# Per-map row maxima and earlier last-block scores in the differential attention loop, across the tensor, scalar and vector engine programs

A Trainium2 kernel in raw Bass, reviewed for correctness before it was run.

## The reference

~~~python
import math
import jax, jax.numpy as jnp
from jax import lax
import numpy as np
D_MODEL = 1024
BATCH = 1
SEQ = 1024
DEPTH = 1
CHUNK = 64
Q_BLOCK = 128
A_HEADS = 8
A_HEAD_DIM = 64
B_Q_HEADS = 16
B_KV_HEADS = 2
B_GROUP = B_Q_HEADS // B_KV_HEADS
B_HEAD_DIM = 64
WINDOW = 128
WINDOW_CHUNKS = WINDOW // CHUNK
NUM_BUCKETS = 32
MAX_DISTANCE = 128
TOTAL_HEADS = A_HEADS + B_Q_HEADS
D_FF = 4 * D_MODEL
DEEPNORM_ALPHA = (2 * DEPTH) ** 0.25
DEEPNORM_BETA = (8 * DEPTH) ** -0.25
LN_EPS = 1e-5
NEG_INF = -1e30
A_QK_WIDTH = A_HEADS * 2 * A_HEAD_DIM
A_V_WIDTH = A_HEADS * 2 * A_HEAD_DIM
B_Q_WIDTH = B_Q_HEADS * B_HEAD_DIM
B_KV_WIDTH = B_KV_HEADS * B_HEAD_DIM
IN_WIDTH = 2 * A_QK_WIDTH + A_V_WIDTH + B_Q_WIDTH + 2 * B_KV_WIDTH + 2 * D_MODEL
kernel_name = 'hybrid_diffattn_swa_sink_gated_deepnorm'
def _split_points():
    sizes = (A_QK_WIDTH, A_QK_WIDTH, A_V_WIDTH, B_Q_WIDTH, B_KV_WIDTH, B_KV_WIDTH, D_MODEL, D_MODEL)
    pts, acc = [], 0
    for s in sizes[:-1]:
        acc += s
        pts.append(acc)
    return pts
def layer_norm(x, g, b):
    xf = x.astype(jnp.float32)
    mu = jnp.mean(xf, axis=-1, keepdims=True)
    var = jnp.mean(jnp.square(xf - mu), axis=-1, keepdims=True)
    y = (xf - mu) * lax.rsqrt(var + LN_EPS) * g.astype(jnp.float32) + b.astype(jnp.float32)
    return y.astype(x.dtype)
def t5_bucket(rel):
    half = NUM_BUCKETS // 2
    max_exact = half // 2
    sign = jnp.where(rel > 0, half, 0)
    n = jnp.abs(rel)
    nf = jnp.maximum(n, 1).astype(jnp.float32)
    large = max_exact + (jnp.log(nf / max_exact) / math.log(MAX_DISTANCE / max_exact) * (half - max_exact)).astype(jnp.int32)
    large = jnp.minimum(large, half - 1)
    return sign + jnp.where(n < max_exact, n, large)
def diff_attention(q, k, v, bias_table, lam, subln_g, lambda_init):
    bsz, s_len = q.shape[0], q.shape[1]
    nblk = s_len // Q_BLOCK
    scale = A_HEAD_DIM ** -0.5
    kpos = jnp.arange(s_len)
    kchunk = kpos // CHUNK
    vf = v.astype(jnp.float32)
    tbl = bias_table.astype(jnp.float32)
    def block(i):
        qb = lax.dynamic_slice_in_dim(q, i * Q_BLOCK, Q_BLOCK, axis=1)
        qpos = i * Q_BLOCK + jnp.arange(Q_BLOCK)
        bias = jnp.transpose(tbl[t5_bucket(kpos[None, :] - qpos[:, None])], (2, 0, 1))
        mask = kchunk[None, :] <= (qpos // CHUNK)[:, None]
        s = jnp.einsum('bqhmd,bkhmd->bhmqk', qb, k).astype(jnp.float32) * scale + bias[None, :, None]
        s = jnp.where(mask, s, NEG_INF)
        p = jax.nn.softmax(s, axis=-1)
        attn = p[:, :, 0] - lam * p[:, :, 1]
        return jnp.einsum('bhqk,bkhe->bqhe', attn, vf)
    o = lax.map(block, jnp.arange(nblk))
    o = jnp.moveaxis(o, 0, 1).reshape(bsz, s_len, A_HEADS, 2 * A_HEAD_DIM)
    o = o * lax.rsqrt(jnp.mean(jnp.square(o), axis=-1, keepdims=True) + LN_EPS) * subln_g.astype(jnp.float32)
    o = o * (1.0 - lambda_init)
    return o.reshape(bsz, s_len, A_HEADS * 2 * A_HEAD_DIM).astype(q.dtype)
def window_attention(q, k, v, bias_table, sinks):
    bsz, s_len = q.shape[0], q.shape[1]
    nblk = s_len // Q_BLOCK
    scale = B_HEAD_DIM ** -0.5
    def band(t):
        tp = jnp.pad(t, ((0, 0), (Q_BLOCK, 0), (0, 0), (0, 0)))
        tb = tp.reshape(bsz, nblk + 1, Q_BLOCK, B_KV_HEADS, B_HEAD_DIM)
        return jnp.concatenate([tb[:, :-1], tb[:, 1:]], axis=2)
    kb, vb = band(k), band(v)
    qb = q.reshape(bsz, nblk, Q_BLOCK, B_KV_HEADS, B_GROUP, B_HEAD_DIM)
    qi = jnp.arange(Q_BLOCK)
    kj = jnp.arange(2 * Q_BLOCK) - Q_BLOCK
    bias = bias_table.astype(jnp.float32)[t5_bucket(kj[None, :] - qi[:, None])]
    bias = bias.reshape(Q_BLOCK, 2 * Q_BLOCK, B_KV_HEADS, B_GROUP).transpose(2, 3, 0, 1)
    qc = qi // CHUNK
    kc = jnp.floor_divide(kj, CHUNK)
    local = (kc[None, :] <= qc[:, None]) & (qc[:, None] - kc[None, :] < WINDOW_CHUNKS)
    valid = (jnp.arange(nblk)[:, None] * Q_BLOCK + kj[None, :]) >= 0
    mask = local[None] & valid[:, None, :]
    s = jnp.einsum('bnqgrd,bnkgd->bngrqk', qb, kb).astype(jnp.float32) * scale + bias
    s = jnp.where(mask[None, :, None, None], s, NEG_INF)
    sink = sinks.astype(jnp.float32).reshape(B_KV_HEADS, B_GROUP)[None, None, :, :, None, None]
    m = jnp.maximum(jnp.max(s, axis=-1, keepdims=True), sink)
    e = jnp.exp(s - m)
    p = e / (jnp.sum(e, axis=-1, keepdims=True) + jnp.exp(sink - m))
    o = jnp.einsum('bngrqk,bnkgd->bnqgrd', p, vb.astype(jnp.float32))
    return o.reshape(bsz, s_len, B_Q_WIDTH).astype(q.dtype)
def setup_inputs(seed: int = 0) -> dict:
    key = jax.random.key(seed)
    ks = jax.random.split(key, 24)
    nrm = jax.random.normal
    f_in = D_MODEL ** -0.5
    col_scale = jnp.concatenate([
        jnp.ones((2 * A_QK_WIDTH,)), jnp.full((A_V_WIDTH,), DEEPNORM_BETA),
        jnp.ones((B_Q_WIDTH + B_KV_WIDTH,)), jnp.full((B_KV_WIDTH,), DEEPNORM_BETA),
        jnp.ones((2 * D_MODEL,))]) * f_in
    return {
        'x': nrm(ks[0], (BATCH, SEQ, D_MODEL)),
        'ln_in_g': 1.0 + 0.02 * nrm(ks[1], (D_MODEL,)),
        'ln_in_b': 0.02 * nrm(ks[2], (D_MODEL,)),
        'rel_bias': 0.5 * nrm(ks[3], (NUM_BUCKETS, TOTAL_HEADS)),
        'w_in': nrm(ks[4], (DEPTH, D_MODEL, IN_WIDTH)) * col_scale,
        'lambda_q1': 0.1 * nrm(ks[5], (DEPTH, A_HEAD_DIM)),
        'lambda_k1': 0.1 * nrm(ks[6], (DEPTH, A_HEAD_DIM)),
        'lambda_q2': 0.1 * nrm(ks[7], (DEPTH, A_HEAD_DIM)),
        'lambda_k2': 0.1 * nrm(ks[8], (DEPTH, A_HEAD_DIM)),
        'subln_g': 1.0 + 0.02 * nrm(ks[9], (DEPTH, 2 * A_HEAD_DIM)),
        'sinks': 0.5 * nrm(ks[10], (DEPTH, B_Q_HEADS)),
        'w_branch_a': nrm(ks[11], (DEPTH, A_V_WIDTH, D_MODEL)) * (DEEPNORM_BETA * A_V_WIDTH ** -0.5),
        'w_branch_b': nrm(ks[12], (DEPTH, B_Q_WIDTH, D_MODEL)) * (DEEPNORM_BETA * B_Q_WIDTH ** -0.5),
        'w_out': nrm(ks[13], (DEPTH, D_MODEL, D_MODEL)) * (DEEPNORM_BETA * f_in),
        'ln1_g': 1.0 + 0.02 * nrm(ks[14], (DEPTH, D_MODEL)),
        'ln1_b': 0.02 * nrm(ks[15], (DEPTH, D_MODEL)),
        'w_ff1': nrm(ks[16], (DEPTH, D_MODEL, D_FF)) * (DEEPNORM_BETA * f_in),
        'w_ff2': nrm(ks[17], (DEPTH, D_FF, D_MODEL)) * (DEEPNORM_BETA * D_FF ** -0.5),
        'ln2_g': 1.0 + 0.02 * nrm(ks[18], (DEPTH, D_MODEL)),
        'ln2_b': 0.02 * nrm(ks[19], (DEPTH, D_MODEL)),
    }
def reference(x, ln_in_g, ln_in_b, rel_bias, w_in, lambda_q1, lambda_k1, lambda_q2, lambda_k2, subln_g, sinks, w_branch_a, w_branch_b, w_out, ln1_g, ln1_b, w_ff1, w_ff2, ln2_g, ln2_b):
    bsz, s_len, _ = x.shape
    pts = _split_points()
    h = layer_norm(x, ln_in_g, ln_in_b)
    for l in range(DEPTH):
        lambda_init = 0.8 - 0.6 * math.exp(-0.3 * l)
        proj = h @ w_in[l]
        qa, ka, va, qb, kb, vb, ga, gb = jnp.split(proj, pts, axis=-1)
        lam = (jnp.exp(jnp.sum(lambda_q1[l].astype(jnp.float32) * lambda_k1[l].astype(jnp.float32)))
               - jnp.exp(jnp.sum(lambda_q2[l].astype(jnp.float32) * lambda_k2[l].astype(jnp.float32)))
               + lambda_init)
        ya = diff_attention(
            qa.reshape(bsz, s_len, A_HEADS, 2, A_HEAD_DIM),
            ka.reshape(bsz, s_len, A_HEADS, 2, A_HEAD_DIM),
            va.reshape(bsz, s_len, A_HEADS, 2 * A_HEAD_DIM),
            rel_bias[:, :A_HEADS], lam, subln_g[l], lambda_init)
        yb = window_attention(
            qb.reshape(bsz, s_len, B_KV_HEADS, B_GROUP, B_HEAD_DIM),
            kb.reshape(bsz, s_len, B_KV_HEADS, B_HEAD_DIM),
            vb.reshape(bsz, s_len, B_KV_HEADS, B_HEAD_DIM),
            rel_bias[:, A_HEADS:], sinks[l])
        merged = jax.nn.sigmoid(ga) * (ya @ w_branch_a[l]) + jax.nn.sigmoid(gb) * (yb @ w_branch_b[l])
        h = layer_norm(DEEPNORM_ALPHA * h + merged @ w_out[l], ln1_g[l], ln1_b[l])
        u = jnp.square(jax.nn.relu(h @ w_ff1[l]))
        h = layer_norm(DEEPNORM_ALPHA * h + u @ w_ff2[l], ln2_g[l], ln2_b[l])
    return h
_drawn_inputs = setup_inputs
def setup_inputs(seed=0):
    import zlib
    import numpy as np
    out = dict(_drawn_inputs(seed))
    spreads = {}
    factors = {'lambda_q1': 200.0,
     'lambda_k1': 5.041,
     'lambda_q2': 7.362,
     'lambda_k2': 8.0,
     'subln_g': 26.971,
     'sinks': 200.0,
     'w_branch_b': 14.882,
     'ln1_g': 7.881,
     'ln1_b': 7.885,
     'ln2_g': 24.738,
     'ln2_b': 24.024}
    for name, (base, spread) in spreads.items():
        noise = np.random.default_rng([zlib.crc32(name.encode()), seed]).standard_normal(out[name].shape)
        drawn = base * np.exp(spread * noise) if base else spread * noise
        out[name] = __import__('jax').numpy.asarray(drawn.astype(out[name].dtype))
    for name, factor in factors.items():
        out[name] = (out[name] * factor).astype(out[name].dtype)
    return out
~~~

## The kernel before

This version passed the check below.

Parts that the change does not touch are left out, as marked.

~~~python
import math
from contextlib import ExitStack
import numpy as np
import concourse.bass as bass
from concourse import mybir
F32 = mybir.dt.float32
F32R = mybir.dt.float32r
ALU = mybir.AluOpType
ACT = mybir.ActivationFunctionType
P = 128
SEQ = 1024
DM = 1024
KT = DM // P
NT = SEQ // P
HALF = 512
CHUNK = 64
HD = 64
A_HEADS = 8
B_HEADS = 16
B_PAIRS = B_HEADS // 2
BUCKETS = 32
D_FF = 4 * DM
FF_STEPS = D_FF // (2 * P)
ALPHA = 2.0 ** 0.25
EPS = 1e-5
MASKED = -1e30
LAMBDA_INIT = 0.2
SCALE = HD ** -0.5
LINE = 384
NEAR = 255
Q_A, K_A, V_A, Q_B, K_B, V_B, G_A, G_B = 0, 1024, 2048, 3072, 4096, 4224, 4352, 5376
TILES = ([(k, h) for h in range(A_HEADS) for k in ("qa", "ka", "va")]
# ... lines 33 to 35 left out
TILE = {t: n for n, t in enumerate(TILES)}
FF0 = TILE[("ff", 0)]
FREED_BY_ACT = ("va", "vb", "ga", "gb")
WO_POOL = (2, 4, 6)
WO_ORDER = (0, 1, 2, 4, 5, 3, 6, 7)
ROWS_DVE = 6
B_STEPS = B_PAIRS // 2 * NT
FIRST = 3
ORDER = [(_n, _half) for _half in range(2) for _n in range(FIRST)]
# ... lines 45 to 51 left out
POS = {o: g for g, o in enumerate(ORDER)}
LAST = [max(POS[(_n, 0)], POS[(_n, 1)]) for _n in range(len(TILES))]
B_GROUP = POS[(TILE[("qb", 0)], 1)]
# ... lines 55 to 58 left out
MLP_FREED = freed(False, 2 * FF0 - 1)
BATCHES = []
# ... lines 61 to 72 left out
BATCH = {b: n for n, b in enumerate(BATCHES)}
SCORES = [("a", h, i, m, c) for h in range(A_HEADS) for i in range(NT) for c in range(1 + i // 4) for m in range(2)]
SCORES += [("b", s // NT, s % NT, m, 0) for s in range(B_STEPS) for m in range(2)]
SCORE = {s: n for n, s in enumerate(SCORES)}
def probs_count(n):
    return sum(1 + m % NT // 4 for m in range(n))
HALVES = [1, 1, 2, 2, 1, 2, 2, 1]
FF_ORDER = [(0, 0), (0, 1), (1, 1), (1, 0)]
U_SLOT = [0, 2, 3, 5]
PRODUCTS, QUARTER = 7, 4
PER_STEP = PRODUCTS * QUARTER
RING0 = 2 * NT
FAST = FF_STEPS - 2
TAIL0 = RING0 + PER_STEP * FAST
TAIL = [4, 5, 6, 7, 0, 1, 2, 3]
U_TAIL = {(n, half): b for b, (n, half) in zip((0, 1, 2, 3, 4, 5, 6, 11), [(n + t, half) for n in (0, 2) for t, half in FF_ORDER])}
W2_TAIL = [7, 12, 9, 14]
def program(nc, x, ln_in_g, ln_in_b, rel_bias, w_in, lambda_q1, lambda_k1, lambda_q2, lambda_k2, subln_g, sinks,
            w_branch_a, w_branch_b, w_out, ln1_g, ln1_b, w_ff1, w_ff2, ln2_g, ln2_b, bucket_onehot, identity, out):
    x_spill = nc.dram_tensor("x_spill", (SEQ, DM), F32, kind="Internal").ap()
    o_spill = nc.dram_tensor("o_spill", (SEQ, DM), F32, kind="Internal").ap()
    mix_spill = nc.dram_tensor("mix_spill", (KT, P, SEQ), F32, kind="Internal").ap()
    bias_line = nc.dram_tensor("bias_line", (A_HEADS + B_HEADS, LINE), F32, kind="Internal").ap()
    bias_rows = nc.dram_tensor("bias_rows", (A_HEADS + B_HEADS, P, LINE), F32, kind="Internal").ap()
    with ExitStack() as ctx:
        def sb(name, shape, dt=F32):
            return ctx.enter_context(nc.sbuf_tensor(name, shape, dt))
        def sem(name):
            return ctx.enter_context(nc.semaphore(name))
# ... lines 102 to 117 left out
        ROWS = (slice(0, HD), slice(HD, P))
# ... lines 119 to 177 left out
        banks = [ctx.enter_context(nc.psum_tensor(f"bank{i}", [P, HALF], F32)) for i in range(8)]
        GEMM, SC, TR, PV = banks[0:2], banks[2:5], banks[5:7], banks[7]
        RING = [banks[2], banks[3], banks[4], banks[7]]
# ... lines 181 to 332 left out
        def _(sp):
# ... lines 334 to 364 left out
            def load_bias_a(h):
                if h >= 2:
                    sp.wait_ge(scores_read, SCORE[("a", h - 1, 0, 0, 0)])
                sp.dma_start(bias_a[:, h % 2, SEQ - 2 * P:SEQ], skewed(h, -P, 2 * P)).then_inc(bias_loaded[h % 2], 16)
            def load_residual(t):
                sp.wait_ge(merged_lo, 2 * (t + 1))
                sp.dma_start(res[:, t, :], x_spill[t * P:(t + 1) * P, :]).then_inc(res_loaded[t], 16)
            def load_bias_b(g):
# ... lines 373 to 376 left out
                if g >= 2:
                    sp.wait_ge(scores_read, SCORE[("b", g - 1, 0, 0, 0)])
                for j in range(2):
                    for m in range(2):
                        sp.dma_start(bias_b[g % 2][:, j, m, :], skewed(A_HEADS + 2 * g + j + 8 * m, -CHUNK, 192)).then_inc(bias_b_loaded[g % 2], 16)
            for n in range(2, FF0):
# ... lines 383 to 417 left out
                if kind == "ma" and i == 0:
                    sp.wait_ge(scores_read, SCORE[("b", B_STEPS // NT - 1, NT - 1, 1, 0)] + 1)
                    constants(ln_in_loaded, (ln_in[0], row(ln_in_g)), (ln_in[1], row(ln_in_b)))
                if kind == "ma" and i == KT - 1:
# ... lines 422 to 439 left out
            def load_w2(s, row):
                if row == 0:
                    sp.wait_ge(ring_done, s * PER_STEP + (RING0 - PER_STEP + 2 * QUARTER) if not isinstance(s, int) or s else RING0)
                else:
                    sp.wait_ge(ring_done, s * PER_STEP + RING0)
# ... lines 445 to 491 left out
        def _(pe):
# ... lines 493 to 518 left out
            def scores(units, pieces):
                if units[1] >= 3:
                    pe.wait_ge(scores_read, units[1] - 2)
                for queries, keys, at in pieces:
                    for left, right in ((0, 0), (0, 1), (1, 0)):
                        for m in range(2):
                            rows = slice(m * HD, (m + 1) * HD)
                            mm = pe.matmul(SC[units[m] % 3][:, at:at + keys.stop - keys.start], queries[left][rows],
                                           k_b[right][rows, keys], start=not (left or right), stop=left == 1)
                            if left == 1 and at == pieces[-1][2]:
                                mm.then_inc(scores_done, 1)
# ... lines 530 to 548 left out
                    turn_tokens(n + 4)
            group(1, 0)
            for n in (KT, KT + 1):
                turn_tokens(n)
            for kt in range(0, KT, 2):
                group(2, 0, range(kt, kt + 2))
                turn_tokens(KT + 2 + kt // 2)
            for kt in range(KT):
                pe.wait_ge(h_lo, KT + kt + 1)
                group(0, 1, [kt])
                if kt < 2:
                    turn_tokens(KT + 6 + kt)
            for n in (1, 2):
                group(n, 1)
            pe.wait_ge(line_sb_done, 1)
            def attend_a(h, i):
                n = h * NT + i
                pe.wait_ge(tr_lo, max(BATCH[("pa", h, i, i // 4)], BATCH[("va", h, 1)]) + 1)
                if n:
                    pe.wait_ge(pv_read, n)
                for t in range(i + 1):
                    pe.matmul(PV[:, 0:2 * P], pT[i % 2][0][:, t, :], v_a[:, t, :, :], start=t == 0, stop=False)
                    mm = pe.matmul(PV[:, 0:P], pT[i % 2][1][:, t, :], v_a[:, t, 0, :], start=False, stop=t == i)
                mm.then_inc(pv_done, 1)
            for h in range(A_HEADS):
                at = 0
                for i in range(NT):
                    if i == 0:
                        pe.wait_ge(freed_dve, freed(False, LAST[TILE[("ka", h)]]))
                        pe.wait_ge(q_doubled, h + 1)
                    def block_a(c):
                        keys = slice(c * HALF, min((c + 1) * HALF, (i + 1) * P))
                        for m in range(2):
                            unit = SCORE[("a", h, i, m, c)]
                            if unit >= 3:
                                pe.wait_ge(scores_read, unit - 2)
                            for part in range(2):
                                mm = pe.matmul(SC[unit % 3][:, 0:keys.stop - keys.start], q_a[h % 2][m][part][:, i * P:(i + 1) * P],
                                               k_a[h % 2][m][:, keys], start=part == 0, stop=part == 1)
                            mm.then_inc(scores_done, 1)
                    block_a(0)
                    step = h * NT + i
                    for piece in range(HALVES[i]):
                        group(*ORDER[6 * (h + 1) + at // 2], range(at % 2 * 4, at % 2 * 4 + 4))
                        at += 1
                        if piece == 0:
                            if i >= 4:
                                block_a(1)
                            if step >= 1:
                                for b in range(1 + (step - 1) % NT // 4):
                                    pe.wait_ge(probs_ready, probs_count(step - 1) + b + 1)
                                    transposes(("pa", (step - 1) // NT, (step - 1) % NT, b))
                            if step >= 2:
                                attend_a((step - 2) // NT, (step - 2) % NT)
                            if i == 1:
                                pe.wait_ge(freed_act, freed(True, LAST[TILE[("va", h)]]))
                                for b in range(2):
                                    transposes(("va", h, b))
            def group_b(piece):
                group(*ORDER[B_GROUP + piece // 2], range(piece % 2 * 4, piece % 2 * 4 + 4))
            def scores_b(s):
                g, i = s // NT, s % NT
                half, at = i // 4, i % 4 * P
                if i % 4 == 0:
                    pe.wait_ge(freed_dve, freed(False, POS[(TILE[("qb", 2 * g + 1)], half)]))
                scores([SCORE[("b", g, i, m, 0)] for m in range(2)],
                       [([t[:, half, j, at:at + P] for t in q_b], slice(i * P - CHUNK if i else 0, (i + 1) * P), j * 192 + (0 if i else CHUNK))
                        for j in range(2)])
            def transposes_b(s):
                pe.wait_ge(pb_scaled, s + 1)
                for b in range(2 if s % NT else 1):
                    transposes(("pb", s, b))
            def attend_b(s):
                i = s % NT
                pe.wait_ge(tr_lo, BATCH[("pb", s, 1 if i else 0)] + 1)
                if s == 0:
                    pe.wait_ge(v_zero, 4)
                    pe.wait_ge(pv_read, A_HEADS * NT)
# ... lines 627 to 661 left out
            for kind in ("b", "a"):
                for c in range(KT):
# ... lines 664 to 667 left out
                    for half in range(2):
                        if kind == "a" or c >= 2:
                            group(TILE[("g" + kind, c)], half)
                if kind == "a":
# ... lines 672 to 714 left out
            def result(s):
                for i in range(PRODUCTS):
                    pe.wait_ge(w2_lo, s * PRODUCTS + (i + 1))
                    pe.wait_ge(u_lo, s * PRODUCTS + (i + 1))
                    for t in range(QUARTER):
                        j = i * QUARTER + t
                        if j in (6, 7):
                            pe.wait_ge(freed_dve, s * 4 + (MLP_FREED + j - 3))
                        pe.wait_ge(ring_read, s * PER_STEP + (RING0 + max(j - 7, 0)))
                        three(RING8[j % 8][:, :], [a[:, i, t * P:(t + 1) * P] for a in u],
                              [a[:, i, :] for a in w2], True, True).then_inc(ring_done, 1)
            def last_result():
                pe.wait_ge(w2_lo, FAST * PRODUCTS + 8)
                for g in range(2 * NT):
                    t, half = TAIL[g // 2], g % 2
                    if g % NT == 0:
                        pe.wait_ge(u_lo, FAST * PRODUCTS + 7 + g // NT)
                    pe.wait_ge(ring_read, TAIL0 + max(g - 5, 0))
                    for n in range(4):
                        mm = three(RING8[g % 6][:, :], [a[:, U_TAIL[n, t // 4], t % 4 * P:(t % 4 + 1) * P] for a in y_block],
# ... lines 735 to 753 left out
        def _(act):
# ... lines 755 to 833 left out
            group_hi(0, 0)
            normed(NT - 1)
            split_weights(2)
            for n in range(KT, 2 * KT):
                tokens_hi(n)
                if n in (KT + 1, KT + 6):
                    group_hi(1 + (n - KT) // 6, 0)
            act.wait_ge(lam_dve, 1)
            act.activation(lam_e[:, 2:4], lam_e[:, 0:2], ACT.Exp).then_inc(lam_act, 1)
            group_hi(0, 1)
            group_hi(1, 1)
            split_weights(FIRST)
            group_hi(2, 1)
            def store_rows(n):
                h, i = n // NT, n % NT
                act.wait_ge(o_scaled, n + 1)
                act.dma_start(o_spill[i * P:(i + 1) * P, h * P:(h + 1) * P], o_rows[:, n % 4, :]).then_inc(o_stored[n % 4], 16)
            def out_rows(n, h, i):
                act.wait_ge(pv_read, n + 1)
                act.wait_ge(inv_ready, n + 1)
                if n >= 4:
                    act.wait_ge(o_stored[n % 4], 16 * (n // 4))
                act.activation(o_rows[:, n % 4, :], o_sum[:, n % 2, 0:P], ACT.Copy, scale=inv[:, i % 4, 0:1]).then_inc(o_scaled, 1)
                if n >= 1:
                    act.wait_ge(sq_done, n)
                act.activation(unused[:, :], o_sum[:, n % 2, 0:P], ACT.Square, scale=inv[:, i % 4, 0:1],
                               accum_out=sq_sum[:, i, h:h + 1]).then_inc(sq_done, 1)
                if n >= 1:
                    store_rows(n - 1)
            def exp_a(h, i):
                act.wait_ge(max_ready, h * NT + i + 1)
                for m in range(2):
                    e = act.activation(s_a[:, i % 2, m, 0:(i + 1) * P], s_a[:, i % 2, m, 0:(i + 1) * P], ACT.Exp,
                                       bias=neg_max[:, i % 2, m:m + 1], accum_out=sums[:, i % 2, m:m + 1])
                e.then_inc(exp_done, 1)
            double_queries(0)
            act.wait_ge(spilled, 16 * NT)
            for h in range(A_HEADS):
                at = 0
                for i in range(NT):
                    step = h * NT + i
                    if i < 4:
                        exp_a(h, i)
                    for piece in range(HALVES[i]):
                        done = ORDER[6 * (h + 1) + at // 2] if at % 2 else None
                        if done and i != 1:
                            group_hi(*done)
                        at += 1
                        if piece == 0:
                            if step >= 1:
                                for b in range(1 + (step - 1) % NT // 4):
                                    batch_hi(("pa", (step - 1) // NT, (step - 1) % NT, b))
                            if i >= 4:
                                exp_a(h, i)
                            if i == 1:
                                for b in range(2):
                                    batch_hi(("va", h, b))
                                group_hi(*done)
                    if step >= 2:
                        out_rows(step - 2, (step - 2) // NT, (step - 2) % NT)
                    if i == 5 and h < A_HEADS - 1:
                        double_queries(h + 1)
                    splits_at = (1, 4, 5) if h == A_HEADS - 1 else (1, 4, 6)
                    if i in splits_at:
                        split_weights(3 * (h + 1) + splits_at.index(i) + 1)
            def yb_high(c, rows_read):
                act.wait_ge(scores_done, SCORE[("b", rows_read // NT, rows_read % NT, 1, 0)] + 1)
                act.wait_ge(ob_read, (c // 2 + 1) * NT)
                act.activation(y[0][:, c, :], res[:, c, :], ACT.Copy).then_inc(yb_hi, 1)
            def gate_raw(n, half):
                act.wait_ge(gemm_done, POS[(n, half)] + 1)
                act.activation(res[:, TILES[n][1], half * HALF:(half + 1) * HALF], GEMM[POS[(n, half)] % 2][:, :], ACT.Copy).then_inc(freed_act, 1)
            def o_rows_b(s):
                g, i = s // NT, s % NT
                act.wait_ge(pv_done, A_HEADS * NT + s + 1)
                act.activation(res[:, 2 * g:2 * g + 2, i * P:(i + 1) * P], PV[:, 0:2 * P].rearrange("p (j q) -> p j q", j=2), ACT.Copy).then_inc(ob_read, 1)
            def probs_hi(s):
                for b in range(2 if s % NT else 1):
                    batch_hi(("pb", s, b))
            for s in range(B_STEPS):
                slot, first = s % 2, 0 if s % NT else CHUNK
                act.wait_ge(max_ready, A_HEADS * NT + s + 1)
                act.wait_ge(sink_set, s + 1)
                for c in range(4):
                    e = act.activation(s_b[:, slot, c, first:193], s_b[:, slot, c, first:193], ACT.Exp,
                                       bias=neg_max4[:, slot, c:c + 1], accum_out=sums4[:, slot, c:c + 1])
                e.then_inc(exp_done, 1)
                if s == 0:
                    for b in range(2):
                        batch_hi(("pa", A_HEADS - 1, NT - 1, b))
                    out_rows(A_HEADS * NT - 2, A_HEADS - 1, NT - 2)
                if s == 1 or s % 2 == 0 and 2 <= s < B_STEPS - 4:
                    group_hi(*ORDER[B_GROUP + s // 2])
                if s == 1:
                    out_rows(A_HEADS * NT - 1, A_HEADS - 1, NT - 1)
                    store_rows(A_HEADS * NT - 1)
                    act.wait_ge(v_zero, 2)
                    for b in range(2):
                        batch_hi(("vb", 0, b))
                if s >= B_STEPS - 2:
                    act.wait_ge(yb_lo, 1)
                    gate_raw(TILE[("gb", 0)], s - (B_STEPS - 2))
                if s >= 1:
                    probs_hi(s - 1)
                if s >= 2:
                    o_rows_b(s - 2)
                if s % NT in (1, 3):
                    split_weights(TILE[("qb", 0)] + s // NT * 2 + s % NT // 2 + 2)
                if s == B_STEPS - 4:
                    yb_high(0, B_STEPS - 5)
            yb_high(1, B_STEPS - 1)
            split_weights(TILE[("gb", 2)])
# ... lines 946 to 958 left out
            for kind in ("b", "a"):
                for c in range(KT):
# ... lines 961 to 975 left out
                    for half in range(2):
                        if kind == "a" or c >= 2:
                            group_hi(TILE[("g" + kind, c)], half)
                if kind == "b":
# ... lines 980 to 1059 left out
        def _(pool):
# ... lines 1061 to 1099 left out
            set_sink(1)
            pool.wait_ge(scores_read, SCORE[("b", 0, 0, 0, 0)])
            for part in range(2):
                pool.memset(v_side[part].bitcast(F32), 0.0).then_inc(v_zero, 1)
            for s in range(B_STEPS):
# ... lines 1105 to 1110 left out
                if s % NT:
                    pool.tensor_tensor(p_b[:, slot, HALF:768].rearrange("p (c k) -> p c k", c=4), s_b[:, slot, :, 0:CHUNK],
                                       inv4[:, slot, :].unsqueeze(2).broadcast_to([P, 4, CHUNK]), ALU.mult)
                pool.tensor_tensor(p_b[:, slot, 0:HALF].rearrange("p (c k) -> p c k", c=4), s_b[:, slot, :, CHUNK:192],
                                   inv4[:, slot, :].unsqueeze(2).broadcast_to([P, 4, P]), ALU.mult).then_inc(pb_scaled, 1)
                if s == 0:
                    pool.wait_ge(pv_done, A_HEADS * NT)
# ... lines 1118 to 1131 left out
            for t in range(ROWS_DVE, NT):
                pool.wait_ge(res_loaded[t], 16)
                for at in range(0, DM, HALF):
                    ins = pool.tensor_tensor(res[:, t, at:at + HALF], res[:, t, at:at + HALF], ln_in[0][:, at:at + HALF], ALU.mult)
                ins.then_inc(h_gained[1], 1)
                pool.wait_ge(h_gained[1], t - ROWS_DVE + 1)
# ... lines 1138 to 1184 left out
        def _(dve):
            ticks = [0]
            def link(ins):
                ticks[0] += 1
                ins.then_inc(dve_chain, 1)
                dve.wait_ge(dve_chain, ticks[0])
            def batch_lo(batch, scale=None):
                dve.wait_ge(tr_hi, BATCH[batch] + 1)
                for (dst, src), (hi, _) in zip(batch_views(batch, 1), batch_views(batch, 0)):
                    if scale is None:
                        ins = dve.tensor_tensor(dst, src, hi.bitcast(F32), ALU.subtract)
                    else:
                        ins = dve.scalar_tensor_tensor(dst, src, scale, hi.bitcast(F32), ALU.mult, ALU.subtract)
                ins.then_inc(tr_lo, 1)
            def qk_lo(n, half):
# ... lines 1200 to 1213 left out
                for hi, lo, src in pieces:
                    ins = dve.scalar_tensor_tensor(lo, src, 1.0 if kind in ("ka", "kb") else SCALE, hi.bitcast(F32), ALU.mult, ALU.subtract)
                ins.then_inc(freed_dve, 1)
            def moments(n, t):
                s = n % 4
                for half in range(2):
                    ins = dve.bn_stats(stats[:, 6 * half:6 * half + 6], res[:, t, half * HALF:(half + 1) * HALF])
                link(ins)
                link(dve.bn_aggr(mean_var[:, 2 * s:2 * s + 2], stats))
                dve.tensor_scalar(neg_mean[:, s:s + 1], mean_var[:, 2 * s:2 * s + 1], -1.0, None, ALU.mult).then_inc(var_ready, 1)
            def scales(t):
                s = t % 4
                dve.wait_ge(std_done, t + 1)
                link(dve.reciprocal(rstd[:, s:s + 1], std[:, s:s + 1]))
                dve.wait_ge(var_ready, t + 1)
                dve.tensor_tensor(neg_mean[:, s:s + 1], neg_mean[:, s:s + 1], rstd[:, s:s + 1], ALU.mult).then_inc(rstd_ready, 1)
            def tokens_full(n):
                kt = n % KT
# ... lines 1232 to 1234 left out
                dve.tensor_scalar(h_full[:, n % 4, :], TR[n % 2][:, :], gb_cols[:, kt:kt + 1], gb_cols[:, KT + kt:KT + kt + 1],
                                  ALU.mult, ALU.add).then_inc(h_full_done, 1)
            def centre_row(n, t, gain, dst):
                s = n % 4
                link(dve.tensor_tensor(stats[:, 2:3], stats[:, 0:1], stats[:, 1:2], ALU.add))
                dve.tensor_scalar(neg_mean[:, s:s + 1], stats[:, 2:3], -1.0 / DM, None, ALU.mult).then_inc(mean_ready, 1)
                dve.wait_ge(mean_ready, n - NT + 1)
                dve.scalar_tensor_tensor(dst, res[:, t, :], neg_mean[:, s:s + 1], gain, ALU.add, ALU.mult).then_inc(ln_gain, 1)
            def finish_row(n, t, src, shift):
                s = n % 4
                dve.wait_ge(std_done, n + 1)
                link(dve.reciprocal(rstd[:, s:s + 1], std[:, s:s + 1]))
                dve.wait_ge(ln_gain, n - NT + 1)
                dve.scalar_tensor_tensor(res[:, t, :], src, rstd[:, s:s + 1], shift, ALU.mult, ALU.add).then_inc(ln_done, 1)
            def row_and_sum(t, half, bank):
                cols = slice(half * HALF, (half + 1) * HALF)
# ... lines 1251 to 1260 left out
            dve.wait_ge(gb_turned, 1)
            link(dve.tensor_copy(gb_cols, PV[:, 0:2 * KT]))
            moments_in(4)
            def weights_lo(n):
# ... lines 1265 to 1283 left out
            for m in range(2):
                ins = dve.tensor_tensor(lam_rows[:, 2 * m, :], lam_rows[:, 2 * m, :], lam_rows[:, 2 * m + 1, :], ALU.mult)
            link(ins)
            for m in range(2):
                ins = dve.reduce_sum(lam_e[:, m:m + 1], lam_rows[:, 2 * m, :], mybir.AxisListType.X)
            ins.then_inc(lam_dve, 1)
            dve.tensor_scalar(sub_g, sub_g, 1.0 - LAMBDA_INIT, None, ALU.mult)
            dve.tensor_copy(sink_b.rearrange("p g (j m) -> p g j m", m=2), sink.rearrange("p (m g j) -> p g j m", m=2, j=2))
            dve.tensor_scalar(neg_sink.rearrange("p g (j m) -> p g j m", m=2), sink.rearrange("p (m g j) -> p g j m", m=2, j=2), -1.0, None, ALU.mult)
            dve.wait_ge(lam_act, 1)
            link(dve.tensor_tensor(neg_lam, lam_e[:, 3:4], lam_e[:, 2:3], ALU.subtract))
            link(dve.tensor_scalar(neg_lam, neg_lam, -LAMBDA_INIT, None, ALU.add))
            for n in range(2):
                qk_lo(n, 1)
# ... lines 1298 to 1305 left out
            def combine(n):
                i, slot = n % NT, n % 2
                dve.wait_ge(exp_done, n + 1)
                if n >= 4:
                    dve.wait_ge(sq_done, n - 3)
                link(dve.reciprocal(inv[:, n % 4, :], sums[:, slot, :]))
                link(dve.scalar_tensor_tensor(coef[:, slot:slot + 1], sums[:, slot, 0:1], neg_lam, inv[:, n % 4, 1:2], ALU.mult, ALU.mult))
                for c in range(1 + i // 4):
                    p = [s_a[:, slot, m, c * HALF:min((c + 1) * HALF, (i + 1) * P)] for m in range(2)]
                    dve.scalar_tensor_tensor(p[0], p[1], coef[:, slot:slot + 1], p[0], ALU.mult, ALU.add).then_inc(probs_ready, 1)
                dve.sem_inc(inv_ready, 1)
            late = None
            for h in range(A_HEADS):
                at = 0
                dve.wait_ge(bias_ready, h + 1)
                link(dve.memset(bias_a[0:CHUNK, h % 2, SEQ - CHUNK:SEQ], MASKED))
                for i in range(NT):
                    slot = i % 2
                    chunks = 1 + i // 4
                    step = h * NT + i
                    if step >= 2:
                        pi = (h, i - 2) if i >= 2 else (h - 1, NT + i - 2)
                        dve.wait_ge(tr_done, BATCH[("pa",) + pi + (pi[1] // 4,)] + 1)
                    for c in range(chunks):
                        for m in range(2):
                            lo, hi = c * HALF, min((c + 1) * HALF, (i + 1) * P)
                            n = SCORE[("a", h, i, m, c)]
                            dve.wait_ge(scores_done, n + 1)
                            off = (NT - 1 - i) * P
                            dve.tensor_tensor_reduce(out=s_a[:, slot, m, lo:hi], in0=SC[n % 3][:, 0:hi - lo],
                                                     in1=bias_a[:, h % 2, off + lo:off + hi], scale=1.0, scalar=MASKED,
                                                     op0=ALU.add, op1=ALU.max, accum_out=mx[:, slot, m, c:c + 1]).then_inc(scores_read, 1)
                        if c == 0 and i > 4:
                            combine(step - 1)
                        if c == 0 and late is not None:
                            qk_lo(*late)
                            late = None
                    dve.wait_ge(scores_read, SCORE[("a", h, i, 1, chunks - 1)] + 1)
                    if chunks == 2:
                        link(dve.tensor_tensor(mx[:, slot, :, 0], mx[:, slot, :, 0], mx[:, slot, :, 1], ALU.max))
                    dve.tensor_scalar(neg_max[:, slot, :], mx[:, slot, :, 0], -1.0, None, ALU.mult).then_inc(max_ready, 1)
                    if i == 0 and h:
                        combine(step - 1)
                    for piece in range(HALVES[i]):
                        if at % 2 and TILES[ORDER[6 * (h + 1) + at // 2][0]][0] not in FREED_BY_ACT:
                            if piece or i == 1:
                                late = ORDER[6 * (h + 1) + at // 2]
                            else:
                                qk_lo(*ORDER[6 * (h + 1) + at // 2])
                        at += 1
                        if piece:
                            continue
                        if step >= 1:
                            for b in range(1 + (step - 1) % NT // 4):
                                batch_lo(("pa", (step - 1) // NT, (step - 1) % NT, b))
                        if i < 4:
                            combine(step)
                        if step >= 2:
                            sum_halves(step - 2)
                        if i == 1:
                            for b in range(2):
                                batch_lo(("va", h, b))
                            qk_lo(*late)
                            late = None
            def probs_lo(s):
                for b in range(2 if s % NT else 1):
                    batch_lo(("pb", s, b))
            def yb_low(c):
                dve.wait_ge(yb_hi, c + 1)
                dve.tensor_tensor(y[1][:, c, :], res[:, c, :], y[0][:, c, :].bitcast(F32), ALU.subtract).then_inc(yb_lo, 1)
            for s in range(B_STEPS):
                g, i, slot = s // NT, s % NT, s % 2
                first = 0 if i else CHUNK
                if i == 0:
                    dve.wait_ge(bias_b_loaded[g % 2], 64 * (g // 2 + 1))
                    dve.memset(bias_b[g % 2][0:CHUNK, :, :, 2 * CHUNK:192], MASKED)
                    link(dve.memset(bias_b[g % 2][CHUNK:P, :, :, 0:CHUNK], MASKED))
                if s >= 2:
                    dve.wait_ge(pb_scaled, s - 1)
                for m in range(2):
                    n = SCORE[("b", g, i, m, 0)]
                    dve.wait_ge(scores_done, n + 1)
                    for j in range(2):
                        c = 2 * j + m
                        ins = dve.tensor_tensor_reduce(out=s_b[:, slot, c, first:192], in0=SC[n % 3][:, j * 192 + first:(j + 1) * 192],
                                                       in1=bias_b[g % 2][:, j, m, first:], scale=1.0, scalar=MASKED,
                                                       op0=ALU.add, op1=ALU.max, accum_out=mx4[:, slot, c:c + 1])
                    ins.then_inc(scores_read, 1)
                dve.wait_ge(scores_read, SCORE[("b", g, i, 1, 0)] + 1)
                dve.scalar_tensor_tensor(neg_max4[:, slot, :], mx4[:, slot, :], -1.0, neg_sink[:, g, :], ALU.mult, ALU.min).then_inc(max_ready, 1)
                if s == 0:
                    combine(A_HEADS * NT - 1)
                    for b in range(2):
                        batch_lo(("pa", A_HEADS - 1, NT - 1, b))
                    sum_halves(A_HEADS * NT - 2)
                if s == 1 or s % 2 == 0 and 2 <= s < B_STEPS - 4:
                    qk_lo(*ORDER[B_GROUP + s // 2])
                dve.wait_ge(exp_done, A_HEADS * NT + s + 1)
# ... lines 1404 to 1414 left out
            def gated(kind, c, half, dst):
                g = POS[(TILE[(kind, c)], half)]
                cols = slice(half * HALF, (half + 1) * HALF)
                dve.wait_ge(gemm_done, g + 1)
                dve.tensor_tensor(dst[:, c % 4 if dst is mix else c, cols], GEMM[g % 2][:, :], res[:, c, cols], ALU.mult).then_inc(freed_dve, 1)
            def merged_low(n):
                c, cols = n // 2, slice(n % 2 * HALF, (n % 2 + 1) * HALF)
                dve.wait_ge(merged_hi, n + 1)
                dve.tensor_tensor(hT[1][:, c, cols], res[:, c, cols], hT[0][:, c, cols].bitcast(F32), ALU.subtract).then_inc(merged_lo, 1)
            def over_norms(c):
                dve.wait_ge(o_loaded[c], 16)
                for h in range(A_HEADS):
                    z = res[:, c, h * P:(h + 1) * P]
                    ins = dve.tensor_scalar(z, z, sq_sum[:, c, h:h + 1], None, ALU.mult)
                ins.then_inc(y_rows, 1)
            for c in range(2, KT):
# ... lines 1431 to 1433 left out
            for c in range(KT):
# ... lines 1435 to 1438 left out
                if c == KT - 3:
                    dve.wait_ge(y_norm, 1)
                    link(dve.reciprocal(sq_sum[:, :, :], sq_sum[:, :, :]))
                if c >= KT - 2:
                    over_norms(c - (KT - 2))
# ... lines 1444 to 1452 left out
            def residual_row(t):
                dve.wait_ge(res_loaded[t], 16)
                dve.tensor_tensor(res[:, t, :], res[:, t, :], ln_in[0], ALU.mult).then_inc(h_gained[0], 1)
                dve.wait_ge(h_gained[0], t + 1)
                dve.tensor_tensor(res[:, t, :], res[:, t, :], ln_in[1], ALU.add).then_inc(h_rows[0], 1)
# ... lines 1458 to 1460 left out
            for c in range(KT):
                if c == 1:
                    dve.wait_ge(ln_in_loaded, 32)
                    for n in range(2):
                        dve.tensor_scalar(ln_in[n], ln_in[n], ALPHA, None, ALU.mult).then_inc(ln_in_scaled, 1)
                    dve.wait_ge(ln_in_scaled, 2)
                for half in range(2):
# ... lines 1468 to 1477 left out
                    dve.tensor_tensor(res[:, c, cols], res[:, c, cols], mix[:, c % 4, cols], ALU.add).then_inc(mixed, 1)
                    if c or half:
                        merged_low(2 * c + half - 1)
            merged_low(2 * KT - 1)
# ... lines 1482 to 1502 left out
            def hidden_block(s, k, block):
                dve.wait_ge(u_cut, s * 4 + (k + 1))
                dve.scalar_tensor_tensor(block, GEMM[k % 2][:, :], 0.0, block, ALU.max, ALU.mult).then_inc(freed_dve, 1)
            def form(blocks, dst, a, op, b, signal):
                dve.tensor_tensor(blocks[:, dst, :], blocks[:, a, :], blocks[:, b, :], op).then_inc(signal, 1)
            def dve_step(s):
# ... lines 1509 to 1532 left out
                for j in range(PER_STEP):
# ... lines 1534 to 1540 left out
                    else:
                        ins = dve.scalar_tensor_tensor(total, total, ALPHA, bank, ALU.mult, ALU.add)
                    ins.then_inc(ring_read, 1)
            dve_step(0)
# ... lines 1545 to 1592 left out
_INS = ['x', 'ln_in_g', 'ln_in_b', 'rel_bias', 'w_in', 'lambda_q1', 'lambda_k1', 'lambda_q2', 'lambda_k2', 'subln_g',
# ... lines 1594 to 1602 left out
def kernel(**inputs):
# ... lines 1604 to 1610 left out
    for name in _INS + list(constants):
        a = _np.ascontiguousarray(inputs[name] if name in inputs else constants[name])
        arrays[f"in_{name}_dram"] = a
        args.append(nc.dram_tensor(f"in_{name}_dram", a.shape, _mybir.dt.from_np(a.dtype), kind="ExternalInput").ap())
    args.append(nc.dram_tensor("out_0_dram", (1, SEQ, DM), _mybir.dt.float32, kind="ExternalOutput").ap())
# ... lines 1616 to 1619 left out
~~~

## The change

The last query block of each head (`i == NT - 1`) has the longest score rows, so its second key chunk for map 0 is now issued on the tensor engine ahead of the interleaved projection work, using the third score bank. The vector engine is to publish the negated row maximum of each map separately, so `max_ready` counts two per step instead of one. The scalar engine can then start the exponential of map 0 while map 1 is still being scored, and for the last block it does so before the projection pieces. The branch-B wait is rebased to `2 * A_HEADS * NT + s + 1`.

~~~diff
--- before.py
+++ after.py
@@ -575,26 +575,28 @@
                 for i in range(NT):
                     if i == 0:
                         pe.wait_ge(freed_dve, freed(False, LAST[TILE[("ka", h)]]))
                         pe.wait_ge(q_doubled, h + 1)
-                    def block_a(c):
+                    def block_a(c, maps=range(2)):
                         keys = slice(c * HALF, min((c + 1) * HALF, (i + 1) * P))
-                        for m in range(2):
+                        for m in maps:
                             unit = SCORE[("a", h, i, m, c)]
                             if unit >= 3:
                                 pe.wait_ge(scores_read, unit - 2)
                             for part in range(2):
                                 mm = pe.matmul(SC[unit % 3][:, 0:keys.stop - keys.start], q_a[h % 2][m][part][:, i * P:(i + 1) * P],
                                                k_a[h % 2][m][:, keys], start=part == 0, stop=part == 1)
                             mm.then_inc(scores_done, 1)
                     block_a(0)
+                    if i == NT - 1:
+                        block_a(1, [0])
                     step = h * NT + i
                     for piece in range(HALVES[i]):
                         group(*ORDER[6 * (h + 1) + at // 2], range(at % 2 * 4, at % 2 * 4 + 4))
                         at += 1
                         if piece == 0:
                             if i >= 4:
-                                block_a(1)
+                                block_a(1, range(i == NT - 1, 2))
                             if step >= 1:
                                 for b in range(1 + (step - 1) % NT // 4):
                                     pe.wait_ge(probs_ready, probs_count(step - 1) + b + 1)
                                     transposes(("pa", (step - 1) // NT, (step - 1) % NT, b))
@@ -860,10 +862,10 @@
                                accum_out=sq_sum[:, i, h:h + 1]).then_inc(sq_done, 1)
                 if n >= 1:
                     store_rows(n - 1)
             def exp_a(h, i):
-                act.wait_ge(max_ready, h * NT + i + 1)
                 for m in range(2):
+                    act.wait_ge(max_ready, 2 * (h * NT + i) + m + 1)
                     e = act.activation(s_a[:, i % 2, m, 0:(i + 1) * P], s_a[:, i % 2, m, 0:(i + 1) * P], ACT.Exp,
                                        bias=neg_max[:, i % 2, m:m + 1], accum_out=sums[:, i % 2, m:m + 1])
                 e.then_inc(exp_done, 1)
             double_queries(0)
@@ -871,9 +873,9 @@
             for h in range(A_HEADS):
                 at = 0
                 for i in range(NT):
                     step = h * NT + i
-                    if i < 4:
+                    if i < 4 or i == NT - 1:
                         exp_a(h, i)
                     for piece in range(HALVES[i]):
                         done = ORDER[6 * (h + 1) + at // 2] if at % 2 else None
                         if done and i != 1:
@@ -882,9 +884,9 @@
                         if piece == 0:
                             if step >= 1:
                                 for b in range(1 + (step - 1) % NT // 4):
                                     batch_hi(("pa", (step - 1) // NT, (step - 1) % NT, b))
-                            if i >= 4:
+                            if 4 <= i < NT - 1:
                                 exp_a(h, i)
                             if i == 1:
                                 for b in range(2):
                                     batch_hi(("va", h, b))
@@ -911,9 +913,9 @@
                 for b in range(2 if s % NT else 1):
                     batch_hi(("pb", s, b))
             for s in range(B_STEPS):
                 slot, first = s % 2, 0 if s % NT else CHUNK
-                act.wait_ge(max_ready, A_HEADS * NT + s + 1)
+                act.wait_ge(max_ready, 2 * A_HEADS * NT + s + 1)
                 act.wait_ge(sink_set, s + 1)
                 for c in range(4):
                     e = act.activation(s_b[:, slot, c, first:193], s_b[:, slot, c, first:193], ACT.Exp,
                                        bias=neg_max4[:, slot, c:c + 1], accum_out=sums4[:, slot, c:c + 1])
@@ -1339,12 +1341,13 @@
                             combine(step - 1)
                         if c == 0 and late is not None:
                             qk_lo(*late)
                             late = None
-                    dve.wait_ge(scores_read, SCORE[("a", h, i, 1, chunks - 1)] + 1)
-                    if chunks == 2:
-                        link(dve.tensor_tensor(mx[:, slot, :, 0], mx[:, slot, :, 0], mx[:, slot, :, 1], ALU.max))
-                    dve.tensor_scalar(neg_max[:, slot, :], mx[:, slot, :, 0], -1.0, None, ALU.mult).then_inc(max_ready, 1)
+                            if c == chunks - 1:
+                                dve.wait_ge(scores_read, n + 1)
+                                if chunks == 2:
+                                    link(dve.tensor_tensor(mx[:, slot, m, 0:1], mx[:, slot, m, 0:1], mx[:, slot, m, 1:2], ALU.max))
+                                dve.tensor_scalar(neg_max[:, slot, m:m + 1], mx[:, slot, m, 0:1], -1.0, None, ALU.mult).then_inc(max_ready, 1)
                     if i == 0 and h:
                         combine(step - 1)
                     for piece in range(HALVES[i]):
                         if at % 2 and TILES[ORDER[6 * (h + 1) + at // 2][0]][0] not in FREED_BY_ACT:
~~~

## The check

The check is the build for the chip, then a run in the instruction-level simulator with its race detector on. The run must end, and the outputs must be finite and agree with the reference within bounds. The ways it can end:

A. it passes
B. a data race: two accesses to the same memory (SBUF, PSUM or DRAM) that nothing orders, a PSUM bank conflict among them
C. a semaphore race: a wait that different increments can meet, or an increment or clear that is not ordered with a wait and can change what the wait sees
D. deadlock or hang: instructions wait on each other for ever, whether the build finds the cycle, the simulator stops, or the run times out
E. NaN or inf turns up in an output or on the way
F. wrong values: finite, but they differ from the reference by more than the check allows
G. a read of memory that was never written or still holds another tile's data, or an access out of bounds
H. the build refuses the kernel: no space, an operand or instruction that the hardware rules do not allow, or a check of the builder such as low-precision accumulation
I. the chip stops the program with an error

## The review, before the run

**Highest risk: who increments `max_ready`, and how often.** The scalar engine now waits for `2 * (h * NT + i) + m + 1`, so every branch-A step must supply exactly two increments. Branch B then expects 2·8·8 = 128 of them before its own.

The removed code stood at the level of the `for c` loop, so it ran once per step. The new block `if c == chunks - 1:` is indented for the body of `for m in range(2)`. It is not placed there, though.

It follows `late = None`. Between it and the `for m` body stand `if c == 0 and i > 4:` and `if c == 0 and late is not None:`, both one level shallower, so the `m` loop has already closed. The new block has the indentation of `qk_lo(*late)` and `late = None`, so Python makes it part of the body of `if c == 0 and late is not None:`. This is legal syntax; `m` and `n` keep their last values, 1 and the map-1 unit, so the build does not complain.

An increment therefore needs `c == 0`, a pending `late`, and `c == chunks - 1`, which means `chunks == 1` and `i < 4`. Trace one head:
- i=0: nothing is carried in. `HALVES[7]` is 1, so i=7 leaves no `late`.
- i=1: `late` is None at the score loop. It is set at this step's piece and consumed there.
- i=2: `late` is None at the score loop. Its second piece may set it.
- i=3: that `late` can fire the block once, with m=1.
- i≥4: `chunks` is 2, so `c == 0` is never the last chunk and the block cannot fire.

That is at most one increment per head, or 8 over branch A where 128 are needed. Map 0's `neg_max` is never written.

**First stop, h=0, i=0.** `late = None` is set before the loop, so no `max_ready` increment occurs.
- Scalar: `exp_a(0, 0)` waits for `max_ready >= 1` and never reaches `e.then_inc(exp_done, 1)`.
- Vector: it reads units 0 and 1, has no `qk_lo` to run at `at == 0`, and enters `combine(0)`. There `dve.wait_ge(exp_done, n + 1)` needs `exp_done >= 1`. Its next `max_ready` increment lies beyond that wait.
- Tensor: at step 1 it reaches `pe.wait_ge(probs_ready, probs_count(step - 1) + b + 1)`, which is `probs_ready >= 1`. That comes from `combine(0)`.

Scalar and vector wait on each other, and tensor waits behind them. DMA and GpSimd work drains and then stalls. No later program text can release the cycle.

**Checked and safe.**
- Score banks: for i=7 the units are u, u+1 (chunk 0) and u+2 (chunk 1, map 0). Unit u+2 uses the bank of u-1 and waits for `scores_read >= u`, so unit u-1 has been read.
- Tensor issue order: `block_a(1, [0])` then `block_a(1, range(1, 2))` for i=7, and `range(0, 2)` for i=4..6. Each unit is issued once, in `SCORE` order.
- Scalar order: `exp_a` is called once per step. `i < 4 or i == NT - 1` and `4 <= i < NT - 1` partition the trips.
- The branch-B rebase to 128 would be right with two increments per step. The branch-B vector code still gives one per step.
- Shapes: `mx[:, slot, m, 0:1]` and `neg_max[:, slot, m:m + 1]` are legal `[P, 1]` slices. The `chunks == 2` branch is never traced as placed.
- Races: the engines stop at semaphore waits before any newly unordered access. `neg_max` is not written in step 0, and the scalar engine never gets to read it.
- Numerics and NaN: execution does not reach the outputs.

**Least trust:** the block `if c == chunks - 1:` under `if c == 0 and late is not None:`. It belongs directly after the `tensor_tensor_reduce`, inside `for m`.

Chances: A 2%, B 1%, C 1%, D 93%, E 0%, F 1%, G 1%, H 1%, I 0%.

Forecast: D.

## The result

The version deadlocked.

~~~text
DeadlockException: Deadlock detected!
simulate(): machine quiescent with 58 timeline(s) still parked — deadlock:
  core 0 I-10866: parked on SemWait { wait: SyncWait { sync_type: semaphore, id: 125, ant_name: Some("w_hi_done"), wait_mode: sem_ge_imm, wait_value: Some(5), wait_reg: None }, receive_overhead_ns: 35 }
  core 0 I-10867: parked on DeviceAcquire { device: Engine { engine: Pool, component: WAIT_STAGE }, role: OTHER, parts: DeviceParts { mask: 65535, mode: 0 } }
  core 0 I-10868: parked on DeviceAcquire { device: Engine { engine: Pool, component: WAIT_STAGE }, role: OTHER, parts: DeviceParts { mask: 65535, mode: 0 } }
  core 0 I-10869: parked on DeviceAcquire { device: Engine { engine: Pool, component: WAIT_STAGE }, role: OTHER, parts: DeviceParts { mask: 65535, mode: 0 } }
  core 0 I-10871: parked on DeviceAcquire { device: Engine { engine: Pool, component: WAIT_STAGE }, role: OTHER, parts: DeviceParts { mask: 65535, mode: 0 } }
  core 0 I-10872: parked on DeviceAcquire { device: Engine { engine: Pool, component: WAIT_STAGE }, role: OTHER, parts: DeviceParts { mask: 65535, mode: 0 } }
  core 0 I-10873: parked on DeviceAcquire { device: Engine { engine: Pool, component: WAIT_STAGE }, role: OTHER, parts: DeviceParts { mask: 65535, mode: 0 } }
  core 0 I-10874: parked on DeviceAcquire { device: Engine { engine: Pool, component: WAIT_STAGE }, role: OTHER, parts: DeviceParts { mask: 65535, mode: 0 } }
  core 0 I-10876: parked on DeviceAcquire { device: Engine { engine: Pool, component: WAIT_STAGE }, role: OTHER, parts: DeviceParts { mask: 65535, mode: 0 } }
  core 0 I-10881: parked on DeviceAcquire { device: Engine { engine: Pool, component: ISSUE_QUEUE }, role: OTHER, parts: DeviceParts { mask: 65535, mode: 0 } }
  core 0 I-11668: parked on SemWait { wait: SyncWait { sync_type: semaphore, id: 139, ant_name: Some("exp_done"), wait_mode: sem_ge_imm, wait_value: Some(1), wait_reg: None }, receive_overhead_ns: 7 }
  core 0 I-11670: parked on DeviceAcquire { device: Engine { engine: DVE, component: WAIT_STAGE }, role: OTHER, parts: DeviceParts { mask: 65535, mode: 0 } }
  core 0 I-11672: parked on DeviceAcquire { device: Engine { engine: DVE, component: WAIT_STAGE }, role: OTHER, parts: DeviceParts { mask: 65535, mode: 0 } }
  core 0 I-11673: parked on DeviceAcquire { device: Engine { engine: DVE, component: WAIT_STAGE }, role: OTHER, parts: DeviceParts { mask: 65535, mode: 0 } }
  core 0 I-118: parked on SemWait { wait: SyncWait { sync_type: semaphore, id: 126, ant_name: Some("
~~~

## The repair

A later version passed the same check. Against the failing version:

~~~diff
--- before.py
+++ after.py
@@ -1331,28 +1331,28 @@
                     for c in range(chunks):
                         for m in range(2):
                             lo, hi = c * HALF, min((c + 1) * HALF, (i + 1) * P)
                             n = SCORE[("a", h, i, m, c)]
                             dve.wait_ge(scores_done, n + 1)
                             off = (NT - 1 - i) * P
                             dve.tensor_tensor_reduce(out=s_a[:, slot, m, lo:hi], in0=SC[n % 3][:, 0:hi - lo],
                                                      in1=bias_a[:, h % 2, off + lo:off + hi], scale=1.0, scalar=MASKED,
                                                      op0=ALU.add, op1=ALU.max, accum_out=mx[:, slot, m, c:c + 1]).then_inc(scores_read, 1)
+                            if c == chunks - 1:
+                                dve.wait_ge(scores_read, n + 1)
+                                if chunks == 2:
+                                    link(dve.tensor_tensor(mx[:, slot, m, 0:1], mx[:, slot, m, 0:1], mx[:, slot, m, 1:2], ALU.max))
+                                dve.tensor_scalar(neg_max[:, slot, m:m + 1], mx[:, slot, m, 0:1], -1.0, None, ALU.mult).then_inc(max_ready, 1)
                         if c == 0 and i > 4:
                             combine(step - 1)
                         if c == 0 and late is not None:
                             qk_lo(*late)
                             late = None
-                            if c == chunks - 1:
-                                dve.wait_ge(scores_read, n + 1)
-                                if chunks == 2:
-                                    link(dve.tensor_tensor(mx[:, slot, m, 0:1], mx[:, slot, m, 0:1], mx[:, slot, m, 1:2], ALU.max))
-                                dve.tensor_scalar(neg_max[:, slot, m:m + 1], mx[:, slot, m, 0:1], -1.0, None, ALU.mult).then_inc(max_ready, 1)
                     if i == 0 and h:
                         combine(step - 1)
                     for piece in range(HALVES[i]):
                         if at % 2 and TILES[ORDER[6 * (h + 1) + at // 2][0]][0] not in FREED_BY_ACT:
                             if piece or i == 1:
                                 late = ORDER[6 * (h + 1) + at // 2]
                             else:
                                 qk_lo(*ORDER[6 * (h + 1) + at // 2])
                         at += 1
~~~

## Which parts matter

Each of these was run through the same check:

- only the part of the repair at lines 1340 to 1340 (from `if c == 0 and i > 4:`) of the failing version: failed with a data race ("RaceCondition: Single-core race (core 0) / WRITE(small) without proper synchronization with prior op WRITE(small) which is DVE instruction #125, but this WRITE is only synchronized with DVE instructions through #124. / Prior Instruction I-11731 : DVE TensorScalarPtr wait:S[scores_read]>=8 out=[dt.float32@small_set+53:[[260, 128], [1, 1]]] in=[dt.float32@small_set+48:[[260, 128], [1, 1]], -1] op0=AluOpType.mult reverse0=False op1=AluOpType.bypass reverse1=False apply_transpose=False is_tensor_scalar_addr=False is_scalar_tensor_tensor=False is_tensor_tenso")
- only the part of the repair at lines 1345 to 1349 (from `if c == chunks - 1:`) of the failing version: deadlocked, as before

## Why

**The fault.** The change moves the publishing of the negated row maximum from once per step to once per map. The new block begins `if c == chunks - 1:`. It is indented like `late = None` above it, so Python takes it as part of `if c == 0 and late is not None:`. By then the loop `for m in range(2)` has ended.

The block therefore runs only when three things hold: `c == 0`, a projection result is held over in `late`, and `chunks == 1`. The old unconditional increment of `max_ready` was removed in the same hunk. The scalar engine was changed to expect two increments per step: `act.wait_ge(max_ready, 2 * (h * NT + i) + m + 1)`.

**Events at h = 0, i = 0.**
- Vector engine, in code order: it sets `late = None`, then reads units 0 and 1, each adding one to `scores_read`. `late` is None, so the block is skipped and `max_ready` gets nothing. `at` is 0, so no `qk_lo` runs. `if i < 4: combine(step)` then calls `combine(0)`, whose `dve.wait_ge(exp_done, n + 1)` needs 1.
- Scalar engine, in code order: `exp_a(0, 0)` waits for `max_ready` to reach 1, and only after both maps comes `e.then_inc(exp_done, 1)`.

The vector engine's next possible `max_ready` increment stands after `combine(0)`. The scalar engine's first `exp_done` increment stands after its wait for `max_ready`. Neither can move.

The tool shows the vector side: I-11668 parked on `exp_done` with `wait_value: Some(1)`, with later instructions queued behind it at the DVE wait stage. No wait on `max_ready` is named in the printed part, which is cut off.

**What the repair does.** It has two halves, and the runs of parts separate them.
- Inserting the block inside `for m`, right after the `tensor_tensor_reduce`, removes the deadlock of the first step. Each map's last chunk now writes its own `neg_max` column and adds one to `max_ready`. With this half alone the run got past the deadlock and stopped on a data race instead.
- Deleting the misplaced block cures that race. Deleted alone, it leaves branch A with no increment at all, and the run deadlocked as before.

The race report fits the misplaced copy firing a second time. The prior write waits for `scores_read` >= 8. With two units per step for i = 0 to 3, that is unit 7: h = 0, i = 3, m = 1. At i = 2 the second piece has `at` = 3, which can leave a `late` that is consumed at i = 3, where `chunks` is still 1.

There the misplaced copy, with `m` still 1, writes the same `neg_max` column again, and nothing orders it after the first write. It would also raise `max_ready` to 9 after i = 3 instead of 8. That would meet the wait of `exp_a(0, 4)` for map 0 too early. This last step is arithmetic from the code; the checker stopped at the race.

Both halves are needed, and together they restore the intended count instead of quieting the check. The repair leaves the tensor-engine reordering, the earlier `exp_a` at `i == NT - 1` and the rebased branch-B wait untouched. The later version that passed the check is shown as a diff against the failing one, and those lines are not in it.

**Not settled.** The printed text does not name the second write of the race, so taking it as the misplaced copy is an inference. The Pool wait on `w_hi_done` >= 5 fits weight splits that the scalar engine issues later, such as the `split_weights` call at i = 1, but the body of that function is left out.

## On a chip

Yes: the vector and scalar engines would wait on each other's semaphores in the first step, and the run would hang until the runtime's timeout. This rests on the code and on the Trainium skill's page "Debugging Trainium Hangs", which lists an unsatisfiable set of semaphore waits among the usual causes of a kernel hang.

## The review in hindsight

The review named the right line, mechanism and letter. The deciding step was to compare indentation and not follow the apparent purpose: "It follows `late = None`", so the block belongs to `if c == 0 and late is not None:`. It then counted increments per step and found none at h = 0, i = 0, so `combine(0)` waits for `exp_done` >= 1. That is the wait in the tool's message.

Its trace also said that a held-over `late` "can fire the block once, with m=1" at i = 3. The run with only the insertion is consistent with this: the race report names a write waiting for `scores_read` >= 8, which is unit 7, the map-1 unit of i = 3 in head 0.

The stated remedy, directly after the `tensor_tensor_reduce` inside `for m`, is where the repair puts the block. The review found no fault in the bank order and the branch-B rebase, and the repair leaves both unchanged. No real flaw shows. Its line on GpSimd stalling was not traced to a semaphore; the message shows `w_hi_done`.

## What to carry to other kernels

When a signalling block moves into a nested loop, read its indentation against the lines directly above it. A block placed after an unrelated `if`, at the indentation of its body, silently becomes conditional, and leftover loop variables can keep it legal. When a semaphore's count per trip changes, count its increments on the very first trip, where held-over state such as `late` is empty, and compare them with the first wait. In the repair, check both that the signal is issued in the new place and that the old copy is gone: here the first alone raced and the second alone still deadlocked.
